# A change to a kernel

A Trainium2 kernel in Tile. Each change is traced through the code before it is run; then its result is given, and at the end why.

## The inputs

From the reference program:

~~~python
D_MODEL = 1024
BATCH = 1
SEQ = 512
DEPTH = 2
GRID_W = 64
CTX_LEN = 256
HEAD_DIM = 64
BRANCH_WIDTH = D_MODEL // 2
FOURIER_GROUP_DIM = 64
FOURIER_GROUPS = BRANCH_WIDTH // FOURIER_GROUP_DIM
CONV_WIDTH = BRANCH_WIDTH
CONV_KERNEL = 31
GQA_Q_HEADS = BRANCH_WIDTH // HEAD_DIM
GQA_GROUP = 4
GQA_KV_HEADS = GQA_Q_HEADS // GQA_GROUP
DIFF_QK_DIM = HEAD_DIM
DIFF_V_DIM = 2 * HEAD_DIM
DIFF_HEADS = BRANCH_WIDTH // DIFF_V_DIM
N_BRANCH = 4
FFN_HIDDEN = -(-8 * D_MODEL // (3 * 256)) * 256
ROPE_BASE = 10000.0
AXIS_ROT_DIM = HEAD_DIM // 2
Q_BLOCK = 128
EPS = 1e-6
LN_EPS = 1e-5
_IN_SIZES = (BRANCH_WIDTH,
             2 * CONV_WIDTH,
             GQA_Q_HEADS * HEAD_DIM,
             GQA_KV_HEADS * HEAD_DIM,
             GQA_KV_HEADS * HEAD_DIM,
             DIFF_HEADS * 2 * DIFF_QK_DIM,
             DIFF_HEADS * 2 * DIFF_QK_DIM,
             DIFF_HEADS * DIFF_V_DIM,
             N_BRANCH * D_MODEL)
IN_COLS = sum(_IN_SIZES)
~~~

The reference program's inputs, by name, type and shape:

~~~text
x: float32 [1, 512, 1024]
c: float32 [1, 1024]
ctx: float32 [1, 256, 1024]
c_ctx: float32 [1024]
w_ada: float32 [2, 1024, 6144]
b_ada: float32 [2, 6144]
norm_mix: float32 [2, 1024]
w_in: float32 [2, 1024, 7936]
w_four: float32 [2, 512, 1024]
conv_w: float32 [2, 31, 512]
conv_b: float32 [2, 512]
conv_ln_g: float32 [2, 512]
conv_ln_b: float32 [2, 512]
w_conv: float32 [2, 512, 1024]
q_norm: float32 [2, 64]
k_norm: float32 [2, 64]
w_gqa: float32 [2, 512, 1024]
lam_q1: float32 [2, 64]
lam_k1: float32 [2, 64]
lam_q2: float32 [2, 64]
lam_k2: float32 [2, 64]
diff_norm: float32 [2, 128]
w_diff: float32 [2, 512, 1024]
w_out: float32 [2, 1024, 1024]
norm_ffn: float32 [2, 1024]
w_ffn1: float32 [2, 1024, 2816]
w_ffn3: float32 [2, 1024, 2816]
w_ffn2: float32 [2, 2816, 1024]
final_norm: float32 [1024]
~~~

## The kernel

This version passes the check below. Parts that the changes do not touch are left out, as marked.

~~~python
import math
from contextlib import ExitStack
import numpy as np
import concourse.bass as bass
import concourse.tile as tile
from concourse import mybir
from concourse.masks import make_identity
from concourse._compat import with_exitstack
F32 = mybir.dt.float32
F32R = mybir.dt.float32r
AF = mybir.ActivationFunctionType
ALU = mybir.AluOpType
AX = mybir.AxisListType
PSUM = bass.MemoryType.PSUM
DRAM = bass.MemoryType.DRAM
P = 128
D = 1024
NC_ = D // P
X = 512
CT = 256
NTOK = X + CT
DEPTH = 2
FF = 2816
NF = FF // P
KT = 31
EPS = 1e-6
LN_EPS = 1e-5
UB = X + KT - 1 + CT + KT - 1
AB = UB - (KT - 1)
CO = X + KT - 1
OFF_F, OFF_C, OFF_GQ, OFF_GK, OFF_GV, OFF_DQ, OFF_DK, OFF_DV, OFF_G = (
    0, 512, 1536, 2048, 2176, 2304, 2816, 3328, 3840)
def segs(lo, hi):
    out = []
    if lo < X:
        out.append((lo, min(hi, X), 0))
    if hi > X:
        out.append((max(lo, X), hi, 1))
    return out
@with_exitstack
def block_kernel(ctx: ExitStack, tc: tile.TileContext, x, c, ctx_in, c_ctx, w_ada, b_ada, norm_mix, w_in,
# ... lines 42 to 45 left out
    cp = ctx.enter_context(tc.tile_pool(name="cp", bufs=1))
    hp = ctx.enter_context(tc.tile_pool(name="hp", bufs=1))
    accp = ctx.enter_context(tc.tile_pool(name="accp", bufs=8))
    wp = ctx.enter_context(tc.tile_pool(name="wp", bufs=4))
    tp = ctx.enter_context(tc.tile_pool(name="tp", bufs=3))
    smp = ctx.enter_context(tc.tile_pool(name="smp", bufs=6))
    dp = ctx.enter_context(tc.tile_pool(name="dp", bufs=1, space=DRAM))
    def ttile(n=512, name="t"):
        t = tp.tile([P, 512], F32, tag="t", name=name)
        return t[:, :n]
    ident = cp.tile([P, P], F32, name="ident")
    make_identity(nc, ident)
    ones2 = cp.tile([P, 2], F32, name="ones2")
    nc.vector.memset(ones2, 1.0)
    half2 = cp.tile([P, 2], F32, name="half2")
# ... lines 61 to 63 left out
    mean1 = cp.tile([P, 1], F32, name="mean1")
    nc.vector.memset(mean1, 1.0 / 512)
    mhalf = cp.tile([P, 16], F32, name="mhalf")
    nc.vector.memset(mhalf, -0.5)
    cosT = cp.tile([P, X], F32, name="cosT")
    sinT = cp.tile([P, X], F32, name="sinT")
    cols = cp.tile([P, 4, P], F32, name="cols")
    sil = cp.tile([P, NC_, 32], F32, name="sil")
    neglam = cp.tile([P, DEPTH], F32, name="neglam")
    xd = dp.tile([NC_, P, NTOK], F32, name="xd")
    C_BADA, C_NM, C_NF = 0, 96, 112
    mods = {}
    def col(g, i):
        return cols[:, g, i:i + 1]
    psx = ctx.enter_context(ExitStack())
    def ada_steps(l, b, ptile, wtile):
        pa = ptile()
        for k in range(NC_):
            for j in range(4):
                w = wtile()
                c0 = b * 2048 + j * 512
                nc.sync.dma_start(w, w_ada[l, k * P:(k + 1) * P, c0:c0 + 512])
                nc.tensor.matmul(pa[32 * j:32 * j + 32, :512], lhsT=sil[:, k, :], rhs=w,
                                 start=(k == 0), stop=(k == NC_ - 1), tile_position=(0, 32 * j))
            yield
        row = ttile(name="adarow")
        nc.vector.tensor_copy(row, pa[:, :512])
        pt = ptile()
        for q in range(4):
            nc.tensor.transpose(pt[:, q * P:(q + 1) * P], row[:, q * P:(q + 1) * P], ident)
        if b == 0:
            mods[l] = cp.tile([P, 48, 2], F32, tag=f"mod{l}", name=f"mod{l}")
        m = mods[l]
        src = pt[:, :512].rearrange("p (q j r) -> p j q r", q=4, j=4, r=32)[:, :, :, 0:2]
        nc.vector.tensor_copy(m[:, b * 16:(b + 1) * 16, :].rearrange("p (j q) r -> p j q r", j=4), src)
        for r in range(2):
            nc.vector.tensor_add(m[:, b * 16:(b + 1) * 16, r], m[:, b * 16:(b + 1) * 16, r],
                                 cols[:, 0, C_BADA + 48 * l + 16 * b:C_BADA + 48 * l + 16 * (b + 1)])
        def fold(o, cn):
            for r in range(2):
                nc.vector.tensor_scalar(m[:, o:o + 8, r], m[:, o:o + 8, r], 1.0, None, op0=ALU.add)
                nc.vector.tensor_mul(m[:, o:o + 8, r], m[:, o:o + 8, r], cols[:, 0, cn + 8 * l:cn + 8 * l + 8])
        if b == 0:
            fold(8, C_NM)
        if b == 1:
            nc.vector.tensor_scalar(m[:, 16:24, :], m[:, 16:24, :], 0.5, None, op0=ALU.mult)
        if b == 2:
            fold(32, C_NF)
        yield
    xT = []
    with ExitStack() as st:
        ip = st.enter_context(tc.tile_pool(name="ip", bufs=1, reuse_waits="tile"))
        ps = st.enter_context(tc.tile_pool(name="ips", bufs=8, space=PSUM, reuse_waits="tile"))
        rows = [ip.tile([P, P], F32, name=f"rows{g}") for g in range(4)]
# ... lines 118 to 134 left out
        xrow = ip.tile([P, 6, D], F32, name="xrow")
        nc.scalar.dma_start(xrow[:, 0:4], x.rearrange("o (t p) d -> p (o t) d", p=P))
        nc.scalar.dma_start(xrow[:, 4:6], ctx_in.rearrange("o (t p) d -> p (o t) d", p=P))
        for g in (3, 0, 1, 2):
            pc = ps.tile([P, 512], F32, tag="T", name="pc")
# ... lines 140 to 142 left out
        th = smp.tile([P, 16], F32, tag="sil", name="th")
# ... lines 144 to 152 left out
        for cch in range(NC_):
            xc = accp.tile([P, NTOK], F32, tag="acc", name="xT")
            for lo, hi in ((0, 384), (384, 768)):
                pt = ps.tile([P, 512], F32, tag="T", name="ptx")
# ... lines 157 to 160 left out
        for _ in ada_steps(0, 0, lambda: ps.tile([P, 512], F32, tag="T", name="pa"), lambda: ip.tile([P, 512], F32, tag="wada", name="wada", bufs=16)):
# ... lines 162 to 164 left out
        lamv = ip.tile([P, 4, DEPTH, 64], F32, name="lamv")
        for i, v in enumerate((lam_q1, lam_k1, lam_q2, lam_k2)):
            nc.scalar.dma_start(lamv[:, i], v.unsqueeze(0).to_broadcast([P, DEPTH, 64]))
        lq = ip.tile([P, 2, DEPTH, 64], F32, name="lq")
        ls = ip.tile([P, 2, DEPTH], F32, name="ls")
# ... lines 170 to 177 left out
    def rstd(stat, n, scale, eps, name="r"):
        v = smp.tile([P, 16], F32, tag="var", name="var")
        nc.vector.tensor_scalar(v[:, :n], stat, scale, eps, op0=ALU.mult, op1=ALU.add)
        r = smp.tile([P, 16], F32, tag="rst", name=name)
        nc.gpsimd.tensor_tensor(r[:, :n], v[:, :n], mhalf[:, :n], op=ALU.pow)
        return r
    def norm_range(bank, xs, h, mod, oA, oB, lo, hi):
        nt = (hi - lo) // P
        acc = ttile(hi - lo, "nacc")
# ... lines 187 to 193 left out
        pst = bank()
# ... lines 195 to 200 left out
        for k in range(NC_):
            hn = ttile(hi - lo, "hn")
            nc.vector.tensor_mul(hn, xs[k][:, lo:hi], pb[:, :hi - lo])
            for a, b, rr in segs(lo, hi):
                nc.vector.tensor_scalar(hn[:, a - lo:b - lo], hn[:, a - lo:b - lo], mod[:, oA + k, rr:rr + 1],
                                        mod[:, oB + k, rr:rr + 1], op0=ALU.mult, op1=ALU.add)
            nc.scalar.copy(h[:, 0, k, lo:hi], hn)
            nc.vector.tensor_sub(h[:, 1, k, lo:hi], hn, h[:, 0, k, lo:hi])
    def wsplit(st, n):
        wh = wp.tile([P, 4, P], F32R, tag="wh", name="wh")
        nc.scalar.copy(wh[:, :n], st[:, :n])
        wl = wp.tile([P, 4, P], F32R, tag="wl", name="wl")
        nc.vector.tensor_sub(wl[:, :n], st[:, :n], wh[:, :n])
        return [(wh[:, i], wl[:, i]) for i in range(n)]
    def wload(W, r0, c0, nk):
        res = []
        for kb in range(0, nk, 4):
            n = min(4, nk - kb)
            s = wp.tile([P, 4, P], F32, tag="ws", name="ws", bufs=3)
            nc.sync.dma_start(s[:, :n], W[r0 + kb * P:r0 + (kb + n) * P, c0:c0 + P].rearrange("(c p) n -> p c n", p=P))
            res += wsplit(s, n)
        return res
    def wload_pair(W, j):
        res = []
        for kb in range(0, NC_, 4):
            s = wp.tile([P, 4, P], F32, tag="ws", name="ws", bufs=3)
            for a in range(2):
                c0 = OFF_GQ + 64 * (j + 4 * a)
                nc.sync.dma_start(s[:, :, 64 * a:64 * a + 64],
                                  W[kb * P:(kb + 4) * P, c0:c0 + 64].rearrange("(c p) n -> p c n", p=P))
            res += wsplit(s, 4)
        return res
    def wload_gqa(W, c0):
        s = wp.tile([P, 4, P], F32, tag="ws", name="ws", bufs=3)
        for a in range(2):
            nc.sync.dma_start(s[64 * a:64 * a + 64],
                              W[256 * a:256 * a + 256, c0:c0 + P].rearrange("(c p) n -> p c n", p=64))
        return wsplit(s, 4)
    def mm3(o, ws, xh, xl):
        n = len(ws)
        for k in range(n):
            wh, wl = ws[k]
            nc.tensor.matmul(o, lhsT=wh, rhs=xh(k), start=(k == 0), stop=False)
            nc.tensor.matmul(o, lhsT=wh, rhs=xl(k), start=False, stop=False)
            nc.tensor.matmul(o, lhsT=wl, rhs=xh(k), start=False, stop=(k == n - 1))
    for l in range(DEPTH):
        last = l == DEPTH - 1
        NT = X if last else NTOK
        nqt = NT // P
        halves = [(0, X)] if last else [(0, 384), (384, 768)]
        kvh = [(0, 384), (384, 768)]
        mod = mods[l]
        cw = 1 + l
        with ExitStack() as st:
            sp = st.enter_context(tc.tile_pool(name="sp", bufs=10, reuse_waits="tile"))
            pp = st.enter_context(tc.tile_pool(name="pp", bufs=1, space=PSUM, reuse_waits="tile"))
            def stile(shape, dt=F32, name="s"):
                n = 1
                for d in shape:
                    n *= d
                t = sp.tile([P, 2 * NTOK], dt, tag="s", name=name)
                v = t[:, :n]
                if len(shape) == 2:
                    v = v.rearrange("p (a b) -> p a b", a=shape[0])
                if len(shape) == 3:
                    v = v.rearrange("p (a b c) -> p a b c", a=shape[0], b=shape[1])
                return v
            def etile(n=NTOK, name="e"):
                t = sp.tile([P, NTOK], F32, tag="e", name=name, bufs=3)
                return t[:, :n]
            def fbank():
                return pp.tile([P, 512], F32, tag="f", name="pf", bufs=2)
            def bank():
                return pp.tile([P, 512], F32, tag="T", name="pT", bufs=2)
            def sbank():
                return pp.tile([P, 2, NTOK], F32, tag="S", name="pS", bufs=1)
            h = hp.tile([P, 2, NC_, NTOK], F32R, tag="h", name="h")
            for lo, hi in ((0, X), (X, NTOK)):
                norm_range(bank, xT, h, mod, 8, 0, lo, hi)
            for k in range(NC_):
                nc.gpsimd.dma_start(xd[k, :, :NT], xT[k][:, :NT])
            def hh(lo, hi):
                return (lambda k: h[:, 0, k, lo:hi]), (lambda k: h[:, 1, k, lo:hi])
            def gt_tile(n):
                t = sp.tile([P, halves[0][1]], F32, tag="g", name="tg", bufs=2)
                return t[:, :n]
            def unit(ws, lo, hi):
                o = fbank()
                mm3(o[:, :hi - lo], ws, *hh(lo, hi))
                return o[:, :hi - lo]
            r52 = [(0, X)] if last else [(0, X), (X, NTOK)]
            NU = X + KT - 1 if last else UB
            NA = X if last else AB
            def utile(n, name):
                return sp.tile([P, NU], F32, tag="u", name=name, bufs=5)[:, :n]
# ... lines 296 to 313 left out
            def conv_taps():
                for cch in range(4):
                    a = utile(NA, "ca")
                    for t in range(KT):
                        u = ub[cch][:, t:t + NA]
                        w = cols[:, cw, 4 * t + cch:4 * t + cch + 1]
                        if t == 0:
                            nc.vector.tensor_scalar(a, u, w, col(3, 4 * l + cch), op0=ALU.mult, op1=ALU.add)
                        else:
                            nc.vector.scalar_tensor_tensor(a, u, w, a, op0=ALU.mult, op1=ALU.add)
                    ca.append(a)
            NR = 384 if not last else 256
            zs = stile([4, NR], name="zs")
            zd = stile([4, NR], name="zd")
            zm = smp.tile([P, 4, 2], F32, tag="zm", name="zm", bufs=1)
# ... lines 329 to 356 left out
            us = [stile([3, X], name="us") for _ in range(2)]
            for kt, isd, so in nkt:
# ... lines 359 to 365 left out
                if mid:
                    gi = 1 if so else 0
                    pz = bank()
                    for cch in range(4):
                        nc.tensor.matmul(pz[0:1, cch * P:(cch + 1) * P], lhsT=zm[:, cch, gi:gi + 1], rhs=c64,
                                         start=True, stop=True)
                    nc.scalar.copy(us[kt // 3][0:1, kt % 3], pz[0:1])
            yhl = []
            for cch in range(4):
                y = stile([2, NTOK], F32R, "yf")
                po = bank()
                for kt in range(4):
                    nc.tensor.matmul(po, lhsT=us[kt // 3][:, kt % 3, cch * P:(cch + 1) * P], rhs=dft[kt // 2][:, kt % 2],
                                     start=(kt == 0), stop=(kt == 3))
                nc.scalar.copy(y[:, 0, 0:X], po)
                nc.vector.tensor_sub(y[:, 1, 0:X], po, y[:, 0, 0:X])
                if not last:
                    po = bank()
                    for kt in range(4, 6):
                        nc.tensor.matmul(po[:, :CT], lhsT=us[kt // 3][:, kt % 3, cch * P:(cch + 1) * P],
                                         rhs=dftb[:, 1 + kt - 4], start=(kt == 4), stop=(kt == 5))
                    nc.scalar.copy(y[:, 0, X:], po[:, :CT])
                    nc.vector.tensor_sub(y[:, 1, X:], po[:, :CT], y[:, 0, X:])
                yhl.append(y)
            macc = []
            def gate_units(b, yh):
                res = []
                for n in range(NC_):
                    box = {}
                    for hi_, (lo, hi) in enumerate(halves):
                        def f(n=n, lo=lo, hi=hi, hi_=hi_, box=box):
                            if hi_ == 0:
                                box["g"] = wload(w_in[l], 0, OFF_G + b * D + n * P, NC_)
                                if b == 2:
                                    box["y"] = wload_gqa(w_gqa[l], n * P)
                                else:
                                    box["y"] = wload((w_four, w_conv, None, w_diff)[b][l], 0, n * P, 4)
                                if b == 0:
                                    macc.append(accp.tile([P, NTOK], F32, tag="acc", name="macc"))
                            pg = unit(box["g"], lo, hi)
                            tg = gt_tile(hi - lo)
                            nc.scalar.activation(tg, pg, AF.Tanh, scale=0.5)
                            py = fbank()[:, :hi - lo]
                            mm3(py, box["y"], lambda k: yh[k][:, 0, lo:hi], lambda k: yh[k][:, 1, lo:hi])
                            m = macc[n][:, lo:hi]
                            if b == 0:
                                nc.vector.scalar_tensor_tensor(m, tg, 1.0, py, op0=ALU.add, op1=ALU.mult)
                            else:
                                nc.vector.scalar_tensor_tensor(tg, tg, 1.0, py, op0=ALU.add, op1=ALU.mult)
                                nc.vector.tensor_add(m, m, tg)
                        res.append(f)
                return res
            four_units = gate_units(0, yhl)
            def rot_rope(src, o):
                rot = ttile(X, "rot")
                for bl in range(4):
                    nc.gpsimd.dma_start(rot[bl * 32:bl * 32 + 32], src[(bl ^ 1) * 32:(bl ^ 1) * 32 + 32, :X])
                nc.vector.tensor_mul(rot, rot, sinT)
                nc.vector.tensor_mul(src[:, :X], src[:, :X], cosT)
                nc.vector.tensor_add(o[:, :X], src[:, :X], rot)
            def split(src, n, name):
                y = stile([2, NTOK], F32R, name)
                nc.scalar.copy(y[:, 0, :n], src[:, :n])
                nc.vector.tensor_sub(y[:, 1, :n], src[:, :n], y[:, 0, :n])
                return y
            def split_q(e, n):
                y = stile([2, NTOK], F32R, "qhl")
                for a in range(2):
                    p0, p1 = slice(64 * a, 64 * a + 64), slice(64 - 64 * a, 128 - 64 * a)
                    nc.scalar.copy(y[p0, a, :n], e[p0, :n])
                    nc.vector.tensor_sub(y[p1, a, :n], e[p0, :n], y[p0, a, :n])
                return y
            def split_k(e):
                ys = [stile([2, NTOK], F32R, "khl") for _ in range(2)]
                for a in range(2):
                    p0, p1 = slice(64 * a, 64 * a + 64), slice(64 - 64 * a, 128 - 64 * a)
                    nc.scalar.copy(ys[0][p0, a], e[p0])
                    nc.vector.tensor_sub(ys[1][p0, a], e[p0], ys[0][p0, a])
                    for y in ys:
                        nc.gpsimd.dma_start(y[p1, a], y[p0, a])
                return ys
            def qk_gqa(ws, hs, gcol, isq):
                n = hs[-1][1]
                e = sp.tile([P, NT], F32, tag="qe", name="qe", bufs=1) if isq else etile(name="ke")
                pst = bank()
                for lo, hi in hs:
                    pu = unit(ws, lo, hi)
                    sq = ttile(hi - lo, "sq")
                    nc.scalar.activation(sq, pu, AF.Square)
                    nc.scalar.activation(e[:, lo:hi], pu, AF.Copy, scale=gcol)
                    for t in range(lo // P, hi // P):
                        nc.tensor.matmul(pst[:, 2 * t:2 * t + 2], lhsT=sq[:, t * P - lo:(t + 1) * P - lo], rhs=half2,
                                         start=True, stop=True)
                rot_rope(e, e)
                nt = n // P
                r = rstd(pst[:, :2 * nt], 2 * nt, 1.0 / 64, EPS)
                if isq:
                    rq = smp.tile([P, 12], F32, tag="rq", name="rq", bufs=2)
                    nc.vector.tensor_scalar(rq[:, :2 * nt], r[:, :2 * nt], 0.125, None, op0=ALU.mult)
                    return e, rq
                for lo, hi in hs:
                    pr = bank()
                    for t in range(lo // P, hi // P):
                        for a in range(2):
                            nc.tensor.matmul(pr[64 * a:64 * a + 64, t * P - lo:(t + 1) * P - lo],
                                             lhsT=r[:, 2 * t + a:2 * t + a + 1].to_broadcast([P, 64]), rhs=ident,
                                             start=True, stop=True)
                    nc.vector.tensor_mul(e[:, lo:hi], e[:, lo:hi], pr[:, :hi - lo])
                return split_k(e)
            def v_tok(ws, store):
                e = etile(name="vf")
                for lo, hi in kvh:
                    nc.scalar.copy(e[:, lo:hi], unit(ws, lo, hi))
                for a, b in ((0, 4), (4, 6)):
                    pv = bank()
                    for t in range(a, b):
                        nc.tensor.transpose(pv[:, (t - a) * P:(t - a + 1) * P], e[:, t * P:(t + 1) * P], ident)
                    store(pv[:, :(b - a) * P], a, b)
            def scores(q, k, t, ko, nk):
                S = sbank()
                for a in range(2):
                    cuts = [0, 512, NTOK] if a == 0 else [0, 256, NTOK]
                    for c0, c1 in zip(cuts, cuts[1:]):
                        c1 = min(c1, nk)
                        if c0 >= c1:
                            continue
                        for i in range(2):
                            nc.tensor.matmul(S[:, a, c0:c1], lhsT=q[:, a, t * P:(t + 1) * P],
                                             rhs=k[i][:, a, ko + c0:ko + c1], start=(i == 0), stop=(i == 1))
                return S
            def softmax_exp(S, nk, scale):
                nm = smp.tile([P, 2], F32, tag="nm", name="nm")
                ss = smp.tile([P, 2], F32, tag="ss", name="ss")
                nc.vector.reduce_max(nm, S[:, :, :nk], axis=AX.X, negate=True)
                if isinstance(scale, float):
                    nc.vector.tensor_scalar(nm, nm, scale, None, op0=ALU.mult)
                else:
                    nc.vector.tensor_mul(nm, nm, scale)
                es = []
                for a in range(2):
                    e = etile(nk, "e")
                    sc = scale if isinstance(scale, float) else scale[:, a:a + 1]
                    nc.scalar.activation(e, S[:, a, :nk], AF.Exp, bias=nm[:, a:a + 1], scale=sc, accum_out=ss[:, a:a + 1])
                    es.append(e)
                nc.vector.reciprocal(ss, ss)
                return es, ss
            def transp(e, nkt):
                pt = stile([2, 6, P], F32R, "pt")
                for a in range(0, nkt, 4):
                    b = min(nkt, a + 4)
                    pb = bank()
                    for t in range(a, b):
                        nc.tensor.transpose(pb[:, (t - a) * P:(t - a + 1) * P], e[:, t * P:(t + 1) * P], ident)
                    src = pb[:, :(b - a) * P].rearrange("p (t q) -> p t q", q=P)
                    nc.scalar.copy(pt[:, 0, a:b], src)
                    nc.vector.tensor_sub(pt[:, 1, a:b], src, pt[:, 0, a:b])
                return pt
            def krange(t):
                return (0, NTOK) if t < 4 else (X, CT)
            yc = []
            def conv_ln():
                chs = ca
                accs = [etile(name="cs")]
                rr = [(0, X, 0)] if last else [(0, X, 0), (X, NTOK, CO)]
                s = accs[0]
                for a, b, o in rr:
                    nc.vector.tensor_add(s[:, a:b], chs[0][:, o:o + b - a], chs[1][:, o:o + b - a])
                    for i in (2, 3):
                        nc.vector.tensor_add(s[:, a:b], s[:, a:b], chs[i][:, o:o + b - a])
                vs = etile(name="vs")
                for a, b, o in rr:
                    pm = bank()
                    nc.tensor.matmul(pm[:, :b - a], lhsT=mean1.to_broadcast([P, P]), rhs=s[:, a:b], start=True, stop=True)
                    for i in range(4):
                        nc.vector.tensor_sub(chs[i][:, o:o + b - a], chs[i][:, o:o + b - a], pm[:, :b - a])
                        if i == 0:
                            nc.scalar.activation(vs[:, a:b], chs[i][:, o:o + b - a], AF.Square)
                        else:
                            q = ttile(b - a, "csq")
                            nc.scalar.activation(q, chs[i][:, o:o + b - a], AF.Square)
                            nc.vector.tensor_add(vs[:, a:b], vs[:, a:b], q)
                    pst = bank()
                    nt = (b - a) // P
                    for t in range(nt):
                        nc.tensor.matmul(pst[:, t:t + 1], lhsT=vs[:, a + t * P:a + (t + 1) * P], rhs=ones2[:, 0:1],
                                         start=True, stop=True)
                    r = rstd(pst[:, :nt], nt, 1.0 / 512, LN_EPS)
                    pr = bank()
                    for t in range(nt):
                        nc.tensor.transpose(pr[:, t * P:(t + 1) * P], r[:, t:t + 1].to_broadcast([P, P]), ident)
                    for i in range(4):
                        v = chs[i][:, o:o + b - a]
                        nc.vector.tensor_mul(v, v, pr[:, :b - a])
                for i in range(4):
                    for a, b, o in rr:
                        v = chs[i][:, o:o + b - a]
                        nc.scalar.activation(v, v, AF.Identity, scale=col(3, 8 + 4 * l + i), bias=col(3, 16 + 4 * l + i))
                        t = ttile(b - a, "ct")
                        nc.scalar.activation(t, v, AF.Tanh)
                        nc.vector.scalar_tensor_tensor(v, t, 1.0, v, op0=ALU.add, op1=ALU.mult)
            def conv_split():
                rr = [(0, X, 0)] if last else [(0, X, 0), (X, NTOK, CO)]
                for i in range(4):
                    y = stile([2, NTOK], F32R, "yc")
                    for a, b, o in rr:
                        v = ca[i][:, o:o + b - a]
                        nc.scalar.copy(y[:, 0, a:b], v)
                        nc.vector.tensor_sub(y[:, 1, a:b], v, y[:, 0, a:b])
                    yc.append(y)
            kg = qk_gqa(wload(w_in[l], 0, OFF_GK, NC_), kvh, col(3, 44 + l), False)
            vg = stile([6, 2, P], F32R, "vg")
            def store_vg(pv, a, b):
                src = pv.rearrange("p (t g d) -> p t g d", g=2, d=64)
                nc.scalar.copy(vg[:, a:b, :, 0:64], src)
                nc.vector.tensor_sub(vg[:, a:b, :, 64:128], src, vg[:, a:b, :, 0:64])
            v_tok(wload(w_in[l], 0, OFF_GV, NC_), store_vg)
            def ytile(name):
                return sp.tile([P, NT], F32, tag="y", name=name, bufs=4 if last else 2)
            def park(ys, name):
                if last:
                    return
                for i in range(2):
                    if i < len(ys) and not isinstance(ys[i], tuple):
                        d = dp.tile([P, NTOK], F32, name=f"{name}{i}")
                        nc.gpsimd.dma_start(d, ys[i])
                        ys[i] = (d,)
            def unpark(ys, name):
                res = [None] * 4
                for i in (2, 3, 0, 1):
                    y = ys[i]
                    if isinstance(y, tuple):
                        t = ytile(name)
                        nc.gpsimd.dma_start(t, y[0])
                        y = t
                    res[i] = split(y, NT, name)
                return res
            def proj_q(j):
                return qk_gqa(wload_pair(w_in[l], j), halves, col(3, 42 + l), True)
            class Filler:
                def __init__(self, units, steps):
                    self.u, self.n, self.steps, self.i, self.d = units, len(units), steps, 0, 0
                def step(self):
                    self.i += 1
                    want = self.n * self.i // self.steps
                    while self.d < want:
                        self.u[self.d]()
                        self.d += 1
            yg = []
            qn = proj_q(0)
            fill = Filler(four_units, 4 * nqt)
            for j in range(4):
                qe, rq = qn
                q = split_q(qe, NT)
                y = ytile("yg")
                yg.append(y)
                for t in range(nqt):
                    ko, nk = krange(t)
                    S = scores(q, kg, t, ko, nk)
                    es, ss = softmax_exp(S, nk, rq[:, 2 * t:2 * t + 2])
                    if t % 2 == 0:
                        pvs = pp.tile([P, 512], F32, tag="pv", name="pv", bufs=1)
                    k0, nkt_ = ko // P, nk // P
                    for a in range(2):
                        nc.vector.tensor_scalar(es[a], es[a], ss[:, a:a + 1], None, op0=ALU.mult)
                        pt = transp(es[a], nkt_)
                        c0 = a * 256 + (t % 2) * P
                        for w in range(2):
                            for kt in range(nkt_):
                                nc.tensor.matmul(pvs[:, c0:c0 + P], lhsT=vg[:, k0 + kt, a], rhs=pt[:, w, kt],
                                                 start=(kt == 0 and w == 0), stop=(kt == nkt_ - 1 and w == 1))
                    if t % 2 == 1:
                        lo = (t - 1) * P
                        tb = ttile(512, "pvb")
                        nc.scalar.copy(tb[0:64], pvs[64:128])
                        for a in range(2):
                            nc.vector.tensor_add(y[64 * a:64 * a + 64, lo:lo + 256], tb[0:64, 256 * a:256 * a + 256],
                                                 pvs[0:64, 256 * a:256 * a + 256])
                    fill.step()
                    if t == 1 and j < 3:
                        qn = proj_q(j + 1)
                park(yg, "ygd")
            conv_taps()
            conv_ln()
            ygh = unpark(yg, "ygh")
            yd = []
            fill = Filler(gate_units(2, ygh), 4 * nqt)
            def qk_diff(c0, hs):
                n = hs[-1][1]
                ws = wload(w_in[l], 0, c0, NC_)
                e = etile(name="qkd")
                for lo, hi in hs:
                    nc.scalar.copy(e[:, lo:hi], unit(ws, lo, hi))
                rot_rope(e, e)
                return split_k(e) if hs is kvh else split_q(e, n)
            for hd in range(4):
                k = qk_diff(OFF_DK + hd * P, kvh)
                q = qk_diff(OFF_DQ + hd * P, halves)
                v = stile([2, 6, P], F32R, "vd")
                def store_vd(pv, a, b, v=v):
                    src = pv.rearrange("p (t d) -> p t d", d=P)
                    nc.scalar.copy(v[:, 0, a:b], src)
                    nc.vector.tensor_sub(v[:, 1, a:b], src, v[:, 0, a:b])
                v_tok(wload(w_in[l], 0, OFF_DV + hd * P, NC_), store_vd)
                o = ytile("yd")
                yd.append(o)
                for t in range(nqt):
                    ko, nk = krange(t)
                    S = scores(q, k, t, ko, nk)
                    es, ss = softmax_exp(S, nk, 0.125)
                    nc.vector.tensor_mul(ss[:, 1:2], ss[:, 1:2], neglam[:, l:l + 1])
                    nc.scalar.activation(es[1], es[1], AF.Copy, scale=ss[:, 1:2])
                    nc.vector.scalar_tensor_tensor(es[0], es[0], ss[:, 0:1], es[1], op0=ALU.mult, op1=ALU.add)
                    pt = transp(es[0], nk // P)
                    if t % 4 == 0:
                        pvs = pp.tile([P, 512], F32, tag="pv", name="pv", bufs=1)
                    k0 = ko // P
                    nkt_ = nk // P
                    for i, (vi, pi) in enumerate(((0, 0), (1, 0), (0, 1))):
                        for kt in range(nkt_):
                            nc.tensor.matmul(pvs[:, (t % 4) * P:(t % 4 + 1) * P], lhsT=v[:, vi, k0 + kt],
                                             rhs=pt[:, pi, kt], start=(kt == 0 and i == 0),
                                             stop=(kt == nkt_ - 1 and i == 2))
                    if t % 4 == 3 or t == nqt - 1:
                        lo = (t // 4) * 512
                        n = (t + 1) * P - lo
                        nc.scalar.copy(o[:, lo:lo + n], pvs[:, :n])
                    fill.step()
                for lo, hi in halves:
                    sq = ttile(hi - lo, "osq")
                    nc.scalar.activation(sq, o[:, lo:hi], AF.Square)
                    nt = (hi - lo) // P
                    pst = bank()
                    for t in range(nt):
                        nc.tensor.matmul(pst[:, t:t + 1], lhsT=sq[:, t * P:(t + 1) * P], rhs=ones2[:, 0:1],
                                         start=True, stop=True)
                    r = rstd(pst[:, :nt], nt, 1.0 / P, EPS)
                    pr = bank()
                    for t in range(nt):
                        nc.tensor.transpose(pr[:, t * P:(t + 1) * P], r[:, t:t + 1].to_broadcast([P, P]), ident)
                    nc.vector.scalar_tensor_tensor(o[:, lo:hi], o[:, lo:hi], col(3, 40 + l),
                                                   pr[:, :hi - lo], op0=ALU.mult, op1=ALU.mult)
                park(yd, "ydd")
            conv_split()
            ada = []
            if l == 0:
                ada = [ada_steps(0, b, lambda: sbank().rearrange("p a b -> p (a b)"), lambda: etile(512, "wada")) for b in (1, 2)]
            def dense(units):
                for f in units:
                    f()
                    for _ in range(2):
                        if ada:
                            try:
                                next(ada[0])
                            except StopIteration:
                                ada.pop(0)
            ydh = unpark(yd, "ydh")
            dense(gate_units(1, yc))
            dense(gate_units(3, ydh))
        with ExitStack() as st:
            gp = st.enter_context(tc.tile_pool(name="gp", bufs=14, reuse_waits="tile"))
            pf = st.enter_context(tc.tile_pool(name="pf", bufs=1, space=PSUM, reuse_waits="tile"))
            def fbank():
                return pf.tile([P, 512], F32, tag="f", name="pf", bufs=5)
            def tbank():
                return pf.tile([P, 512], F32, tag="T", name="pT", bufs=2)
            mg = []
            xT = []
            oh = [(0, 256), (256, 512)] if last else [(0, X), (X, NTOK)]
            for n in range(NC_):
                mg.append(gp.tile([P, 2, NTOK], F32R, tag="g", name="mg"))
            for lo, hi in oh:
                for n in range(NC_):
                    nc.scalar.copy(mg[n][:, 0, lo:hi], macc[n][:, lo:hi])
                    nc.vector.tensor_sub(mg[n][:, 1, lo:hi], macc[n][:, lo:hi], mg[n][:, 0, lo:hi])
            for n in range(NC_):
                xc = accp.tile([P, NTOK], F32, tag="acc", name="xT")
                nc.gpsimd.dma_start(xc[:, :NT], xd[n, :, :NT])
                xT.append(xc)
            def resid(pu, n, lo, hi, og):
                for a, b, rr in segs(lo, hi):
                    nc.vector.scalar_tensor_tensor(xT[n][:, a:b], pu[:, a - lo:b - lo], mod[:, og + n, rr:rr + 1],
                                                   xT[n][:, a:b], op0=ALU.mult, op1=ALU.add)
            h = hp.tile([P, 2, NC_, NTOK], F32R, tag="h", name="h")
            for lo, hi in oh:
                for n in range(NC_):
                    ws = wload(w_out[l], 0, n * P, NC_)
                    pu = fbank()[:, :hi - lo]
                    mm3(pu, ws, lambda k: mg[k][:, 0, lo:hi], lambda k: mg[k][:, 1, lo:hi])
                    resid(pu, n, lo, hi, 16)
                norm_range(tbank, xT, h, mod, 32, 24, lo, hi)
            ada = []
            if not last:
                ada = [ada_steps(l + 1, b, lambda: pf.tile([P, 512], F32, tag="ada", name="pa"),
                                 lambda: gp.tile([P, 512], F32, tag="wada", name="wada", bufs=4)) for b in range(3)]
            def ffn_up(f, g, rngs):
                w1 = wload(w_ffn1[l], 0, f * P, NC_)
                w3 = wload(w_ffn3[l], 0, f * P, NC_)
                for lo, hi in rngs:
                    p1 = fbank()[:, :hi - lo]
                    mm3(p1, w1, lambda k: h[:, 0, k, lo:hi], lambda k: h[:, 1, k, lo:hi])
                    t = gp.tile([P, 512], F32, tag="tf", name="tf", bufs=2)[:, :hi - lo]
# ... lines 767 to 773 left out
            for gi, grp_ in enumerate(groups):
                gt = []
                for f in grp_:
                    gt.append(gp.tile([P, 2, NTOK], F32R, tag="g", name="g"))
# ... lines 778 to 799 left out
            if last:
                gb = gp.tile([P, 2 * NTOK], F32, tag="g", name="gb")[:, :D]
                nc.gpsimd.dma_start(gb, final_norm.unsqueeze(0).to_broadcast([P, D]))
                for lo, hi in oh:
# ... lines 804 to 817 left out
                    for t in range(nt):
                        ot = gp.tile([P, 2 * NTOK], F32, tag="g", name="ot")
# ... lines 820 to 827 left out
def _consts():
# ... lines 829 to 835 left out
    t_cos = np.tile(cs, (4, 1)).astype(np.float32)
    t_sin = np.concatenate([-sn, sn, -sn, sn], 0).astype(np.float32)
    def dft(L):
        n2 = L // 2
        k = np.arange(n2)[:, None]
        j = np.arange(L)[None, :]
        s = 1.0 / math.sqrt(L * 64)
        a = 2 * np.pi * ((k * j) % L) / L
        lo = -np.sin(a)
        lo[0] = 1.0 - 2.0 * (np.arange(L) % 2)
        return (np.concatenate([np.cos(a), lo], 0) * s).astype(np.float32)
# ... lines 847 to 851 left out
_INS = ['x', 'c', 'ctx', 'c_ctx', 'w_ada', 'b_ada', 'norm_mix', 'w_in', 'w_four', 'conv_w', 'conv_b', 'conv_ln_g',
        'conv_ln_b', 'w_conv', 'q_norm', 'k_norm', 'w_gqa', 'lam_q1', 'lam_k1', 'lam_q2', 'lam_k2', 'diff_norm',
        'w_diff', 'w_out', 'norm_ffn', 'w_ffn1', 'w_ffn3', 'w_ffn2', 'final_norm']
_CONSTS = ['t_cos', 't_sin', 't_dft', 't_dftc', 't_c64', 't_s64']
_OUTS = [((1, X, D), 'float32')]
def kernel(**inputs):
# ... lines 858 to 862 left out
    for name in _INS + _CONSTS:
        a = np.ascontiguousarray(consts[name] if name in consts else inputs[name])
        arrays[f"in_{name}_dram"] = a
        args.append(nc.dram_tensor(f"in_{name}_dram", a.shape, mybir.dt.from_np(a.dtype), kind="ExternalInput").ap())
    for i, (shape, dtype) in enumerate(_OUTS):
        args.append(nc.dram_tensor(f"out_{i}_dram", shape, mybir.dt.from_np(np.dtype(dtype)), kind="ExternalOutput").ap())
# ... lines 869 to 873 left out
~~~

## The check

Each version is built for the chip and then run in the instruction-level simulator with its race detector on. The run must end, and the outputs must be finite and agree with the reference within bounds. A version can fail by a data race, a semaphore race, a deadlock, NaN or inf, wrong values, a read of memory that it has not written, or a refusal by the build. The simulator fills memory that was never written with NaN and refuses most reads of bytes that still belong to an earlier tile. Tile gives a tile its slot at its first write; tiles of one tag take their slots in the order in which the code first writes them, while other ready work may be reordered; a deadlock over slots is found when the kernel is built.

## Change 1, to the kernel above

~~~diff
--- before.py
+++ after.py
@@ -243,6 +243,19 @@
             nc.tensor.matmul(o, lhsT=wh, rhs=xh(k), start=(k == 0), stop=False)
             nc.tensor.matmul(o, lhsT=wh, rhs=xl(k), start=False, stop=False)
             nc.tensor.matmul(o, lhsT=wl, rhs=xh(k), start=False, stop=(k == n - 1))
+    def mm3g(o, ws, xh, xl):
+        n = len(ws)
+        cols_ = o.shape[-1]
+        for k in range(n):
+            wh, wl = ws[k]
+            nc.tensor.matmul(o, lhsT=wh, rhs=xh(k), start=(k == 0), stop=False)
+            nc.tensor.matmul(o, lhsT=wh, rhs=xl(k), start=False, stop=False)
+            nc.tensor.matmul(o, lhsT=wl, rhs=xh(k), start=False, stop=(k == n - 1))
+            if k % 2 == 1:
+                yield 6 * cols_ / 2400.0
+    def drain(g):
+        for _ in g:
+            pass
     for l in range(DEPTH):
         last = l == DEPTH - 1
         NT = X if last else NTOK
@@ -402,11 +415,12 @@
                                     box["y"] = wload((w_four, w_conv, None, w_diff)[b][l], 0, n * P, 4)
                                 if b == 0:
                                     macc.append(accp.tile([P, NTOK], F32, tag="acc", name="macc"))
-                            pg = unit(box["g"], lo, hi)
+                            pg = fbank()[:, :hi - lo]
+                            yield from mm3g(pg, box["g"], *hh(lo, hi))
                             tg = gt_tile(hi - lo)
                             nc.scalar.activation(tg, pg, AF.Tanh, scale=0.5)
                             py = fbank()[:, :hi - lo]
-                            mm3(py, box["y"], lambda k: yh[k][:, 0, lo:hi], lambda k: yh[k][:, 1, lo:hi])
+                            yield from mm3g(py, box["y"], lambda k: yh[k][:, 0, lo:hi], lambda k: yh[k][:, 1, lo:hi])
                             m = macc[n][:, lo:hi]
                             if b == 0:
                                 nc.vector.scalar_tensor_tensor(m, tg, 1.0, py, op0=ALU.add, op1=ALU.mult)
@@ -444,25 +458,31 @@
                     for y in ys:
                         nc.gpsimd.dma_start(y[p1, a], y[p0, a])
                 return ys
-            def qk_gqa(ws, hs, gcol, isq):
+            def qk_gqa(ws, hs, gcol, isq, res):
                 n = hs[-1][1]
                 e = sp.tile([P, NT], F32, tag="qe", name="qe", bufs=1) if isq else etile(name="ke")
-                pst = bank()
+                sqs = []
                 for lo, hi in hs:
-                    pu = unit(ws, lo, hi)
+                    pu = fbank()[:, :hi - lo]
+                    yield from mm3g(pu, ws, *hh(lo, hi))
                     sq = ttile(hi - lo, "sq")
                     nc.scalar.activation(sq, pu, AF.Square)
                     nc.scalar.activation(e[:, lo:hi], pu, AF.Copy, scale=gcol)
+                    sqs.append((sq, lo, hi))
+                rot_rope(e, e)
+                yield None
+                pst = bank()
+                for sq, lo, hi in sqs:
                     for t in range(lo // P, hi // P):
                         nc.tensor.matmul(pst[:, 2 * t:2 * t + 2], lhsT=sq[:, t * P - lo:(t + 1) * P - lo], rhs=half2,
                                          start=True, stop=True)
-                rot_rope(e, e)
                 nt = n // P
                 r = rstd(pst[:, :2 * nt], 2 * nt, 1.0 / 64, EPS)
                 if isq:
                     rq = smp.tile([P, 12], F32, tag="rq", name="rq", bufs=2)
                     nc.vector.tensor_scalar(rq[:, :2 * nt], r[:, :2 * nt], 0.125, None, op0=ALU.mult)
-                    return e, rq
+                    res += [e, rq]
+                    return
                 for lo, hi in hs:
                     pr = bank()
                     for t in range(lo // P, hi // P):
@@ -471,7 +491,7 @@
                                              lhsT=r[:, 2 * t + a:2 * t + a + 1].to_broadcast([P, 64]), rhs=ident,
                                              start=True, stop=True)
                     nc.vector.tensor_mul(e[:, lo:hi], e[:, lo:hi], pr[:, :hi - lo])
-                return split_k(e)
+                res += split_k(e)
             def v_tok(ws, store):
                 e = etile(name="vf")
                 for lo, hi in kvh:
@@ -572,7 +592,8 @@
                         nc.scalar.copy(y[:, 0, a:b], v)
                         nc.vector.tensor_sub(y[:, 1, a:b], v, y[:, 0, a:b])
                     yc.append(y)
-            kg = qk_gqa(wload(w_in[l], 0, OFF_GK, NC_), kvh, col(3, 44 + l), False)
+            kg = []
+            drain(qk_gqa(wload(w_in[l], 0, OFF_GK, NC_), kvh, col(3, 44 + l), False, kg))
             vg = stile([6, 2, P], F32R, "vg")
             def store_vg(pv, a, b):
                 src = pv.rearrange("p (t g d) -> p t g d", g=2, d=64)
@@ -599,40 +620,83 @@
                         y = t
                     res[i] = split(y, NT, name)
                 return res
-            def proj_q(j):
-                return qk_gqa(wload_pair(w_in[l], j), halves, col(3, 42 + l), True)
+            def proj_q(j, res):
+                yield from qk_gqa(wload_pair(w_in[l], j), halves, col(3, 42 + l), True, res)
             class Filler:
-                def __init__(self, units, steps):
-                    self.u, self.n, self.steps, self.i, self.d = units, len(units), steps, 0, 0
-                def step(self):
-                    self.i += 1
-                    want = self.n * self.i // self.steps
-                    while self.d < want:
-                        self.u[self.d]()
-                        self.d += 1
+                def __init__(self, gens, quanta):
+                    self.g = list(gens)
+                    self.left = quanta
+                    self.cost = 0.0
+                    self.b = 0.0
+                def add(self, gen, cost):
+                    self.g.insert(0, gen)
+                    self.cost += cost
+                def run(self, w):
+                    if self.left > 0:
+                        self.b += self.cost * w / self.left
+                    while self.g and self.b > 0:
+                        try:
+                            c_ = next(self.g[0])
+                        except StopIteration:
+                            self.g.pop(0)
+                            continue
+                        if c_ is None:
+                            return
+                        self.b -= c_
+                def flush(self):
+                    while self.g:
+                        drain(self.g.pop(0))
+            def ranges_cost(nmm):
+                return sum(nmm * (hi - lo) / 2400.0 for lo, hi in halves)
+            steps = [(j, t) for j in range(4) for t in range(nqt)]
+            def wt(t):
+                return 1.0 if t < 4 else 0.45
             yg = []
-            qn = proj_q(0)
-            fill = Filler(four_units, 4 * nqt)
-            for j in range(4):
-                qe, rq = qn
-                q = split_q(qe, NT)
-                y = ytile("yg")
-                yg.append(y)
-                for t in range(nqt):
+            qs = [[]]
+            drain(proj_q(0, qs[0]))
+            q0 = split_q(qs[0][0], NT)
+            with tc.manual_schedule(engines={mybir.EngineType.PE}):
+                fill = Filler([f() for f in four_units], sum(3 * wt(t) for _, t in steps))
+                fill.cost = 8 * ranges_cost(36) + 3 * ranges_cost(24)
+                qcur = {0: (q0, qs[0][1])}
+                def issue(i):
+                    j, t = steps[i]
                     ko, nk = krange(t)
+                    q, rq = qcur[j]
                     S = scores(q, kg, t, ko, nk)
-                    es, ss = softmax_exp(S, nk, rq[:, 2 * t:2 * t + 2])
+                    return softmax_exp(S, nk, rq[:, 2 * t:2 * t + 2])
+                nxt = issue(0)
+                for i, (j, t) in enumerate(steps):
+                    if t == 0:
+                        y = ytile("yg")
+                        yg.append(y)
+                    ko, nk = krange(t)
+                    k0, nkt_ = ko // P, nk // P
+                    es, ss = nxt
+                    for a in range(2):
+                        nc.vector.tensor_scalar(es[a], es[a], ss[:, a:a + 1], None, op0=ALU.mult)
+                    if i + 1 < len(steps):
+                        nxt = issue(i + 1)
+                    if t == 1 and j < 3:
+                        qs.append([])
+                        fill.g.insert(0, proj_q(j + 1, qs[j + 1]))
                     if t % 2 == 0:
                         pvs = pp.tile([P, 512], F32, tag="pv", name="pv", bufs=1)
-                    k0, nkt_ = ko // P, nk // P
+                    pts = []
                     for a in range(2):
-                        nc.vector.tensor_scalar(es[a], es[a], ss[:, a:a + 1], None, op0=ALU.mult)
-                        pt = transp(es[a], nkt_)
+                        pts.append(transp(es[a], nkt_))
+                        fill.run(wt(t))
+                    if t == nqt - 2 and j < 3:
+                        assert len(qs[j + 1]) == 2
+                        qcur[j + 1] = None
+                    for a in range(2):
                         c0 = a * 256 + (t % 2) * P
                         for w in range(2):
                             for kt in range(nkt_):
-                                nc.tensor.matmul(pvs[:, c0:c0 + P], lhsT=vg[:, k0 + kt, a], rhs=pt[:, w, kt],
+                                nc.tensor.matmul(pvs[:, c0:c0 + P], lhsT=vg[:, k0 + kt, a], rhs=pts[a][:, w, kt],
                                                  start=(kt == 0 and w == 0), stop=(kt == nkt_ - 1 and w == 1))
+                        if a == 0 and t == nqt - 2 and j < 3:
+                            qcur[j + 1] = (split_q(qs[j + 1][0], NT), qs[j + 1][1])
                     if t % 2 == 1:
                         lo = (t - 1) * P
                         tb = ttile(512, "pvb")
@@ -640,15 +704,24 @@
                         for a in range(2):
                             nc.vector.tensor_add(y[64 * a:64 * a + 64, lo:lo + 256], tb[0:64, 256 * a:256 * a + 256],
                                                  pvs[0:64, 256 * a:256 * a + 256])
-                    fill.step()
-                    if t == 1 and j < 3:
-                        qn = proj_q(j + 1)
-                park(yg, "ygd")
+                    fill.run(wt(t))
+                    if t == nqt - 1:
+                        park(yg, "ygd")
+                fill.flush()
             conv_taps()
             conv_ln()
             ygh = unpark(yg, "ygh")
             yd = []
-            fill = Filler(gate_units(2, ygh), 4 * nqt)
+            class Filler2:
+                def __init__(self, units, steps):
+                    self.u, self.n, self.steps, self.i, self.d = units, len(units), steps, 0, 0
+                def step(self):
+                    self.i += 1
+                    want = self.n * self.i // self.steps
+                    while self.d < want:
+                        drain(self.u[self.d]())
+                        self.d += 1
+            fill = Filler2(gate_units(2, ygh), 4 * nqt)
             def qk_diff(c0, hs):
                 n = hs[-1][1]
                 ws = wload(w_in[l], 0, c0, NC_)
@@ -711,7 +784,7 @@
                 ada = [ada_steps(0, b, lambda: sbank().rearrange("p a b -> p (a b)"), lambda: etile(512, "wada")) for b in (1, 2)]
             def dense(units):
                 for f in units:
-                    f()
+                    drain(f())
                     for _ in range(2):
                         if ada:
                             try:
~~~

### Trace

1. Hunks in diff order.
 - `mm3g`, `drain`: `mm3` as a generator, with a yield after every second k; cost `6 * cols_ / 2400.0`.
 - `gate_units.f`: becomes a generator. PSUM tag "f" (bufs=2), pool `wp` tags "wh"/"wl" (bufs=4).
 - `qk_gqa`: generator; both `sq` tiles (tag "t", bufs=3) are kept over `rot_rope`; statistics follow `yield None`; results go to `res`.
 - `kg`: filled through `drain`.
 - `Filler`: interleaves generators by a budget; `add` is unused.
 - GQA loop: under `tc.manual_schedule(engines={mybir.EngineType.PE})`; scores of step i+1 are issued ahead; two `pt` tiles (tag "s", bufs=10); `proj_q` is put in front at t == 1; `split_q` moves.
 - `Filler2`, `dense`: drain whole units.

2. Arithmetic of `mm3g`. gate: 8 k's give yields at k = 1, 3, 5, 7; the branch matmul with 4 k's gives 2. `start=(k == 0)` and `stop=(k == n - 1)` match `mm3`. An accumulation left open between yields keeps its own "f" tile. The Trainium skill's PSUM page says a first matmul's flag clears bits over its bank and quadrants. Tag "f", "T", "S" and "pv" tiles are each whole banks, so another group's start cannot clear the open one. This closes.

3. Closures. `n, lo, hi, hi_, box` are defaults of `f`, and `mm3g` calls its lambdas while `f` runs with those same values. In `qk_gqa`, `*hh(lo, hi)` binds at the call. `q, rq = qcur[j]` in `issue` is read at once. No late binding remains.

4. PSUM space: "f" 2 banks, "T" 2, "pv" 1, "S" 2*768*4 = 6144 bytes = 3 banks; 8 in all, unchanged. With a gate unit suspended in `pg`, one "f" slot is held; `proj_q` uses the other for its first half, frees it after the Square and Copy activations, and takes it again. Slots come from a free pool, so this does not stop.

5. Tag "t": `sq0`, `sq1`, `rot` make 3 of 3. `rot` is released by its add, which precedes everything after `yield None`; "pvb" then fits. For the last layer's `proj_q` there is a single `sq`. Closed.

6. Tag "e", bufs=3: es of step i (2) and of step i+1 (2) make 4. The second exp of i+1 needs es[0] of step i, released by `transp(es[0], nkt_)`. On PE, scores(i+1) come before those transposes and do not depend on that exp; the ACT copies of `transp` may be scheduled ahead because ACT is not in the manual set. No cycle here.

7. Tag "s" in the loop: `yhl` 4, `kg` 2, `vg` 1, `q` 1, `pts` 2 = 10. The new q is written after the a=0 products release pts[0], and the old q had its last scores issued at t == nqt-2 through `issue(i + 1)`. Ten slots hold.

8. The budget, layer 0. `halves` = (0,384),(384,768), nqt = 6. Weights per j: 4 + 0.9 = 4.9; quanta 3*4.9*4 = 58.8. ranges_cost(36) = 11.52, ranges_cost(24) = 7.68; cost = 92.16 + 23.04 = 115.2. One run with w = 1 adds 1.959; one yield costs 6*384/2400 = 0.96.
 - Step 0, run 1: 1.959, 0.999, 0.039, -0.921: 3 yields.
 - Run 2: 1.038, 0.078, -0.882: 2 yields.
 - Run 3: 1.077, 0.117, -0.843: 2 yields.
 Seven yields in all. The first half of n = 0 takes six (4 for `pg`, 2 for `py`), so the seventh is in the second half: suspended in `pg` after k = 0 and 1.

9. Weight slots at that point. `wload(w_in[l], 0, OFF_G + b * D + n * P, NC_)` makes 8 k's in pieces of 4: two "wh" tiles and two "wl". `box["y"]` with nk = 4 makes one more of each. Three of four "wh" slots are live: the first g tile is still needed at k = 2, 3, the second at k = 4..7, and y in the second half's `py`. None can be released yet.

10. Step 1: `fill.g.insert(0, proj_q(j + 1, qs[j + 1]))` at t == 1. The next `fill.run` calls `next(self.g[0])`, so `wload_pair` runs: `for kb in range(0, NC_, 4)` makes two "wh" and two "wl" tiles. The first takes slot four. Where does the second get one? It needs a release of g0, g1, y or its own first tile.
 - Its own first tile is read again in `proj_q`'s second half (k = 0..3 for 384..768), after the second tile is read at k = 4 of the first half.
 - g0, g1 and y are released only by the gate's remaining matmuls. `run` always advances `self.g[0]`, and `proj_q` stays in front until StopIteration; even `yield None` only returns. So the gate's remaining matmuls are all written after all of `proj_q`'s matmuls.

11. Could PE run the gate's later matmuls first? The loop is inside `tc.manual_schedule(engines={mybir.EngineType.PE})`. Its definition is not printed; by its name, and with PE as its only engine, PE keeps the written order. Then `proj_q` at k = 4 waits for the second "wh"; that tile waits for a slot; the slot waits for gate k = 3 at the earliest; and that matmul stands behind `proj_q` k = 4. "wl" has the same count of 5 over 4. No other engine's reordering frees a slot, since all readers of these tiles are PE matmuls apart from `wsplit`'s own `tensor_sub`. The cycle closes.

12. Did earlier code stand in the same place? There `proj_q(j + 1)` ran only after `fill.step()` had finished whole units, so every box's last matmuls preceded it. The diff leaves `wp` at bufs=4.

13. The assertion `len(qs[j + 1]) == 2` at t == 4: 8 yields cost 7.68 and nine runs' worth is available over steps 1 to 3, so it is met. For the last layer 1.28 per yield against 1.6 per run reaches `yield None` by the fourth run and completion by the fifth, just before the check. No build refusal from this.

14. Weighing: values, PSUM groups and the other tags hold. The "wh"/"wl" demand of five tiles over four slots at layer 0, step 1 is met on every schedule that keeps PE in written order, and would be found while building. The forecast is a deadlock over slots; the remaining doubt is the exact meaning of the manual schedule.

Verdict before the run: it deadlocks (chance of passing: 9 in 100).

### Result

The version deadlocked.

~~~text
DeadlockException: Deadlock detected!
Tile wh_1973 (needed by I-1974, InstTensorCopy from kernel.py::211) is waiting for a slot of tag 'wh' (without tag= or offset=, a tile's tag is its name) of pool 'wp' (bufs=4); all of that tag's slots are held by wh_1828, wh_1834, wh_1840, wh_1966.
Tile ws_2242 (needed by I-2243, InstDMACopy from kernel.py::220) is waiting for a slot of tag 'ws' (without tag= or offset=, a tile's tag is its name) of pool 'wp' (bufs=3); all of that tag's slots are held by ws_1970, ws_2230, ws_2236.
If the tiles on a line above must be live at the same time, raise bufs= for their tag or give some of them another tag.
  line 942, in kernel: with tile.TileContext(nc, schedule_with_timeline_sim=True) as tc:
~~~

## Trying a fix

Steps 9 to 11 found it: wh_1828, wh_1834 and wh_1840 match the gate's three tiles, wh_1966 and wh_1973 the projection's two. The repair must finish the started gate block, both halves, before `proj_q`; five slots instead would cost SBUF that is nearly full.

~~~diff
--- before.py
+++ after.py
@@ -678,7 +678,8 @@
                     if i + 1 < len(steps):
                         nxt = issue(i + 1)
-                    if t == 1 and j < 3:
+                    if t == 0 and j < 3:
                         qs.append([])
-                        fill.g.insert(0, proj_q(j + 1, qs[j + 1]))
+                        pos = len(fill.g) - (NC_ - len(macc)) * len(halves)
+                        fill.g.insert(pos, proj_q(j + 1, qs[j + 1]))
                     if t % 2 == 0:
                         pvs = pp.tile([P, 512], F32, tag="pv", name="pv", bufs=1)
~~~

`macc` counts started blocks, so `pos` lies behind their remaining generators and at most three "wh" slots are live. Waiting costs budget, hence insertion at t == 0. In the last layer the projections finish by about runs 5, 18 and 30, against limits of 8, 20 and 32; layer 0 has more room. An undiscovered cycle over "s", "e" or "t" under the fixed PE order is the main risk. Chance of passing: 77 in 100.

The patched version passed the check.

The run confirms that five tiles no longer meet four "wh" slots, and that no cycle over "s", "e" or "t" was behind it; the patched version was not run on a chip.

"The repair must finish the started gate block" is too strong: a `proj_q` that loaded its weights again for each range would also fit.

The patch cures the fault. It gives up the start at t == 1 and the freedom to cut into a gate block. The budget and the written PE order stay. Moving to t == 0 was not tested alone.

## Why change 1 failed

The deciding rule, from the code and the message: the reads that free a wanted slot must be able to run before the work that waits for it. So a weight holder may start over a suspended one only where the tiles that both must hold at once fit the slots.

The passing kernel met the same five tiles: after t == 1 its `step` had run 16*2//24 = 1 unit, which is half of a gate block. PE was free there, so the second range's k = 0..3 could likely run first in the other "f" bank and release the first tile (not run).

On a chip. The build stops while the instructions are being ordered, so no program exists and nothing reaches a chip.

The trace in hindsight. The forecast of the trace was right, and for the right cause. Steps 8 to 11 decided it, and the four holders in the message fit their count.

Step 12 is false: "every box's last matmuls preceded it". A layer-0 box spans two units, and after t == 1 the old `step` had run one of 16, so `box` was still live with three tiles. Free PE order was the likely protection, which the step missed.

Step 11 rested on a guess about `manual_schedule`; the result supports written PE order. Step 13's finding that the assertion is met likely held for the failing version, since the error surfaced at `TileContext`, after the code had been traced. The patched version inserts `proj_q` elsewhere, and its build passed the same assertion.

To carry over. When work on an engine held to written order is split into resumable pieces, count per tag the tiles a suspended piece still holds plus those of any piece placed in front of it. Check also whether the old code survived the same count only through reordering.
